# A change to a kernel

A Trainium2 kernel in raw Bass. Each change is traced through the code before it is run; then its result is given, and at the end why.

## The inputs

From the reference program:

~~~python
D_MODEL = 1024
BATCH = 1
SEQ = 2048
DEPTH = 1
GRID_W = 64
CTX_LEN = 256
RET_HEAD_DIM = 128
RET_WIDTH = D_MODEL // 2
RET_HEADS = RET_WIDTH // RET_HEAD_DIM
RET_CHUNK = 128
RET_EPS = 1e-5
ROPE_BASE = 10000.0
RWKV_HEAD_DIM = 64
RWKV_WIDTH = D_MODEL // 2
RWKV_HEADS = RWKV_WIDTH // RWKV_HEAD_DIM
DECAY_LORA = 64
ICLR_LORA = 64
GATE_LORA = 128
RWKV_EPS = 64e-5
N_EXPERTS = 16
EXPERT_FF = 1024
CAPACITY_FACTOR = 2
N_MOD = 6
NORM_EPS = 1e-6
STATE_SIZES = (RET_WIDTH, RET_WIDTH, RWKV_WIDTH, RWKV_WIDTH, DECAY_LORA, ICLR_LORA)
QUERY_SIZES = (RET_WIDTH, RET_WIDTH, RWKV_WIDTH, GATE_LORA, 2 * D_MODEL)
STATE_COLS = sum(STATE_SIZES)
IN_COLS = STATE_COLS + sum(QUERY_SIZES)
SHIFT_STATE_COLS = 2 * RWKV_WIDTH + DECAY_LORA + ICLR_LORA
SHIFT_QUERY_COLS = RWKV_WIDTH + GATE_LORA
SHIFT_COLS = SHIFT_STATE_COLS + SHIFT_QUERY_COLS
kernel_name = 'hybrid_retention_rwkv7_ecmoe_dit_layer'
_drawn_inputs = setup_inputs
def setup_inputs(seed: int = 0) -> dict:
    key = jax.random.key(seed)
    ks = iter(jax.random.split(key, 32))
    f32 = jnp.float32
    def nrm(shape, scale):
        return scale * jax.random.normal(next(ks), shape, f32)
    L, D = DEPTH, D_MODEL
    ret_init = jnp.log(-jnp.log1p(-(2.0 ** (-5.0 - jnp.arange(RET_HEADS, dtype=f32)))))
    return {
        'x': nrm((BATCH, SEQ, D), 1.0),
        'c': nrm((BATCH, D), 1.0),
        'ctx': nrm((BATCH, CTX_LEN, D), 1.0),
        'c_ctx': nrm((D,), 1.0),
        'w_mod': nrm((L, D, N_MOD * D), 0.5 * D ** -0.5),
        'b_mod': nrm((L, N_MOD * D), 0.02),
        'norm_g': 1.0 + nrm((L, 4, D), 0.05),
        'w_in': nrm((L, D, IN_COLS), D ** -0.5),
        'ret_log_decay': ret_init[None, None, :] + nrm((L, 2, RET_HEADS), 0.1),
        'ret_gn_g': 1.0 + nrm((L, RET_WIDTH), 0.05),
        'rwkv_mu': jax.random.uniform(next(ks), (L, 2, SHIFT_COLS), f32, 0.0, 0.5),
        'rwkv_k_k': 0.85 + nrm((L, RWKV_WIDTH), 0.05),
        'rwkv_k_a': 1.0 + nrm((L, RWKV_WIDTH), 0.05),
        'rwkv_r_k': nrm((L, RWKV_WIDTH), 0.1),
        'rwkv_w0': jax.random.uniform(next(ks), (L, 2, RWKV_WIDTH), f32, -6.0, 0.0),
        'rwkv_w2': nrm((L, 2, DECAY_LORA, RWKV_WIDTH), 0.5 * DECAY_LORA ** -0.5),
        'rwkv_a0': nrm((L, 2, RWKV_WIDTH), 0.1),
        'rwkv_a2': nrm((L, 2, ICLR_LORA, RWKV_WIDTH), ICLR_LORA ** -0.5),
        'rwkv_g2': nrm((L, GATE_LORA, RWKV_WIDTH), GATE_LORA ** -0.5),
        'rwkv_ln_g': 1.0 + nrm((L, RWKV_WIDTH), 0.05),
        'rwkv_ln_b': nrm((L, RWKV_WIDTH), 0.02),
        'w_br_ret': nrm((L, RET_WIDTH, D), RET_WIDTH ** -0.5),
        'w_br_rwkv': nrm((L, RWKV_WIDTH, D), RWKV_WIDTH ** -0.5),
        'w_out': nrm((L, D, D), D ** -0.5),
        'w_router': nrm((L, D, N_EXPERTS), D ** -0.5),
        'w_gate': nrm((L, N_EXPERTS, D, EXPERT_FF), D ** -0.5),
        'w_up': nrm((L, N_EXPERTS, D, EXPERT_FF), D ** -0.5),
        'w_down': nrm((L, N_EXPERTS, EXPERT_FF, D), EXPERT_FF ** -0.5),
    }
def setup_inputs(seed=0):
    import zlib
    import numpy as np
    out = dict(_drawn_inputs(seed))
    spreads = {}
    factors = {'rwkv_ln_b': 7.867, 'rwkv_a0': 3.592, 'rwkv_w2': 2.667}
    for name, (base, spread) in spreads.items():
        noise = np.random.default_rng([zlib.crc32(name.encode()), seed]).standard_normal(out[name].shape)
        drawn = base * np.exp(spread * noise) if base else spread * noise
        out[name] = jnp.asarray(drawn.astype(out[name].dtype))
    for name, factor in factors.items():
        out[name] = (out[name] * factor).astype(out[name].dtype)
    return out
~~~

## The kernel

This version passes the check below. Parts that the changes do not touch are left out, as marked.

~~~python
from contextlib import ExitStack
import numpy as np
import concourse.bass as bass
from concourse import mybir
F32 = mybir.dt.float32
F32R = mybir.dt.float32r
BF16 = mybir.dt.bfloat16
F16 = mybir.dt.float16
I32 = mybir.dt.int32
U32 = mybir.dt.uint32
ALU = mybir.AluOpType
ACT = mybir.ActivationFunctionType
AX = mybir.AxisListType
P = 128
D = 1024
KT = D // P
# ... lines 17 to 21 left out
WH, WD = 8, 64
# ... lines 23 to 33 left out
class Room:
# ... lines 35 to 48 left out
    def sb(self, name, shape, dt=F32):
        return self.stack.enter_context(self.nc.sbuf_tensor(f"{self.tag}__{name}", list(shape), dt))
    def ps(self, name, shape, dt=F32):
        return self.stack.enter_context(self.nc.psum_tensor(f"{self.tag}__{name}", list(shape), dt))
    def sem(self, name, start=None):
        self.sems.append((self.nc.alloc_semaphore(f"{self.tag}__{name}"), self.start if start is None else start))
# ... lines 55 to 98 left out
def rwkv_chunks(nc, T, hold):
    C, HC, NG, GH, LEV, B, LB = P, 64, 2, 4, 5, 4, 3
    SLABS = 2 * NT
    LAST = SLABS - 1
    with Room(nc, "rwc") as room:
        sb, sem = room.sb, room.sem
        ident = hold["ident"]
        ident2 = sb("ident2", [P, HC])
        ident2b = sb("ident2b", [P, HC], F16)
        ones32 = sb("ones32", [P, 32])
        quad = sb("quad", [P, 2, 4, HC])
        level = sb("level", [P, 2, LEV, HC])
        first = sb("first", [P, 2, HC])
        firstb = sb("firstb", [P, 2, HC], F16)
        scanm = sb("scanm", [P, 4, C])
        ways, both, bon = [[sb(f"{n}{u}", [P, m, 4, C]) for u in range(LB)] for n, m in (("ways", 3), ("both", 3), ("bon", 1))]
# ... lines 115 to 121 stand in the diff
        ATb, Tb, TTb, Xb, ErH, TTh = [sb(n, [P, NG, GH, HC], F16) for n in ("ATb", "Tb", "TTb", "Xb", "ErH", "TTh")]
        T32, TT32, ImT, Er = [sb(n, [P, NG, GH, HC]) for n in ("T32", "TT32", "ImT", "Er")]
        Gr = [sb(f"Gr{u}", [P, NG, GH, HC]) for u in range(2)]
        R, U, yo = [[sb(f"{n}{t}", [P, 4 * WD]) for t in range(2)] for n in ("R", "U", "yo")]
        TTm = sb("TTm", [P, NG, GH, HC])
        H = [sb(f"H{d}", [P, 4, WD]) for d in range(2)]
        Hb = [sb(f"Hb{d}", [P, 4, WD]) for d in range(2)]
        fl = sb("fl", [P, 2, 4])
        F = [sb(f"F{u}", [P, 2, 4, WD]) for u in range(B)]
        dl = [sb(f"dl{d}", [P, 4]) for d in range(2)]
# ... lines 132 to 144 stand in the diff
        const_in, scan_in, zero_ok, copy_ok = [sem(n) for n in ("const_in", "scan_in", "zero_ok", "copy_ok")]
        lds, lsg = [[sem(f"{n}{u}") for u in range(LB)] for n in ("lds", "lsg")]
        N = dict(m1=2, trm=3, bonm=1, t0m=2, xm=2 * LEV, tm=2 * LEV, ttm=LEV, em=2, gm=4, vm0=1, vm1=1, rhm0=1, rhm1=1, uum0=1, uum1=1, ym0=1, ym1=1, sm0=1, sm1=1,
                 m1d=4, xb0=2, tt0=2, xd=2 * LEV, ed=2, erc=2, gd=4, hadd0=1, hadd1=1, hup0=1, hup1=1,
                 scan=1, dd=1, dd2=1, fld=1, dld=1, betad=1, kappad=1,
                 atb=2, tbc=2 * LEV, ttc=LEV - 1, t32=2, tt32=1, eal=1, erho=1, ebk=1, fex=1, trc=3, bonc=1,
                 rhc0=1, rhc1=1, uc0=1, uc1=1, yc0=1, yc1=1, al=1, rho=1, imt=2, tth=1, tti=1)
        S = {n: sem(n) for n in N}
# ... lines 153 to 156 left out
        def at(name, j, k=None):
            return N[name] * j + (N[name] if k is None else k) + START
# ... lines 159 to 162 left out
        def _(sp):
            def swapped(t, src, landed, j):
                u = j % LB
                rows, out = src[:, ds(slab_at(j), C)].rearrange("(n p) t -> p n t", p=P), t[u][:, :, :, :].rearrange("p m q t -> p (m q) t")
                sp.dma_start(out[0:HC, :, :], rows[0:HC, :, :]).then_inc(landed[u], 16)
                for s in range(2):
                    sp.dma_start(out[HC:P, :, side(s)], rows[HC:P, :, side(1 - s)]).then_inc(landed[u], 16)
# ... lines 170 to 173 left out
            def load_bonus(j):
                sp.dma_start(ld[j % LB]["bon"], T["bon"][j % 2, :, ds(slab_at(j), C)].rearrange("(q p) t -> p q t", p=P)).then_inc(lds[j % LB], 16)
# ... lines 176 to 178 left out
            def store_rows(j, t):
                s = turn_of(j, t)
                sp.wait_ge(S[f"yc{t}"], at(f"yc{t}", j))
                heads = T["y"][j % 2, ds(slab_at(j) + HC * s, HC), :].rearrange("t (q e c) -> t e q c", q=4, e=2)
                for e in range(2):
                    sp.dma_start(heads[:, e, :, :], yo[t][side(e ^ s), :].rearrange("t (q c) -> t q c", q=4)).then_inc(y_out[t], 16)
# ... lines 185 to 191 left out
            for s in range(2):
                sp.dma_start(first[side(s), :, :], T["first"][0:HC, :, 0:HC]).then_inc(const_in, 16)
                sp.dma_start(quad[side(s), :, :, :], T["quad"][0:HC, :, :, 0:HC]).then_inc(const_in, 16)
                sp.dma_start(level[side(s), :, :, :], T["level"][0:HC, :, 0:LEV, 0:HC]).then_inc(const_in, 16)
# ... lines 196 to 234 left out
        def _(gp):
# ... lines 236 to 240 left out
            def carried(j):
# ... lines 242 to 248 left out
                elif j:
                    gp.wait_ge(S["rho"], at("rho", 0))
# ... lines 251 to 253 left out
                for e in range(2):
# ... lines 255 to 257 left out
                    gp.tensor_tensor(fl[side(e), 0, :], enter[:, :, s], dl[d][side(e), :], ALU.add)
                    last = gp.tensor_tensor(fl[side(e), 1, :], enter[:, :, o], leave[:, :, s], ALU.add)
                    ways.append(leave[:, :, o])
                last.then_inc(S["fld"], 1)
                gp.wait_ge(S["fld"], at("fld", j))
                for e in range(2):
                    last = gp.tensor_copy(dl[d][side(e), :], ways[e])
                last.then_inc(S["dld"], 1)
            def alpha(j):
                gp.wait_ge(lds[j % LB], 16 * NLD * (j // LB + 1) + START)
                gp.wait_ge(S["dld"], at("dld", j))
# ... lines 269 to 278 stand in the diff
                    gp.wait_ge(S["ed"], at("ed", j - 1, g + 1))
                gp.tensor_tensor(ImT[:, g, :, :], ident2[:, None, :].to_broadcast([P, GH, HC]), T32[:, g, :, :],
                                 ALU.subtract).then_inc(S["imt"], 1)
            def rounded_inverse(j):
# ... lines 283 to 285 left out
                gp.tensor_copy(TTh[:, :, :, :], TT32[:, :, :, :]).then_inc(S["tth"], 1)
                gp.tensor_tensor(TTm[:, :, :, :].rearrange("p g h c -> p (g h) c"), TT32[:, :, :, :].rearrange("p g h c -> p (g h) c"),
                                 ident2[:, None, :].to_broadcast([P, NG * GH, HC]), ALU.subtract).then_inc(S["tti"], 1)
# ... lines 289 to 301 left out
        def _(act):
            cp = lambda out, in_, n: act.activation(out, in_, ACT.Copy).then_inc(S[n], 1)
# ... lines 304 to 311 left out
            def scale_al(j):
                x1, s1, x2, s2 = scales(j)
                if j:
                    act.wait_ge(S["al"], at("al", j - 1))
                act.activation(e_al[:, :, :], x2[:, :, :], ACT.Exp, scale=s2).then_inc(S["eal"], 1)
            def scale_rho(j):
                x1, s1, x2, s2 = scales(j)
                if j:
                    act.wait_ge(S["rho"], at("rho", j - 1))
                act.activation(e_rho[:, :, :], x1[:, :, :], ACT.Exp, scale=-s1).then_inc(S["erho"], 1)
            def carry(j):
# ... lines 323 to 325 left out
                act.activation(F[j % B][:, :, :, :], fl[:, :, :, None].to_broadcast([P, 2, 4, WD]), ACT.Exp, scale=-DEC).then_inc(S["fex"], 1)
# ... lines 327 to 337 left out
            def bonus(j):
# ... lines 339 to 341 left out
                cp(bo[:, :], XB[0][:, 0:C], "bonc")
            def copies(l, j):
                for g in range(NG):
                    if l:
                        act.wait_ge(S["tm"], at("tm", j, 2 * (l - 1) + g + 1))
                    else:
                        act.wait_ge(S["t0m"], at("t0m", j, g + 1))
                    cp(Tb[:, g, :, :], h4(TP[g]), "tbc")
# ... lines 350 to 366 stand in the diff
                    if j:
                        act.wait_ge(S["em"], at("em", j - 1, g + 1))
                        act.wait_ge(S["imt"], at("imt", j - 1, g + 1))
                    cp(T32[:, g, :, :], h4(TP[g]), "t32")
                act.wait_ge(S["ttm"], at("ttm", j))
                if j:
                    act.wait_ge(S["gd"], at("gd", j - 1))
                    act.wait_ge(S["tth"], at("tth", j - 1))
                cp(TT32[:, :, :, :].rearrange("p g h c -> p (g h c)"), TTP[:, :], "tt32")
# ... lines 376 to 380 left out
            act.activation(ident2b[:, :], ident2[:, :], ACT.Copy).then_inc(copy_ok, 1)
            act.activation(firstb[:, :, :], first[:, :, :], ACT.Copy).then_inc(copy_ok, 1)
            for g in range(NG):
                coupling(0, g)
            for k in range(3):
                turned(0, k)
            bonus(0)
# ... lines 388 to 413 stand in the diff
                    copies(4, h)
                if prepare:
                    carry(n)
                if inverting:
# ... lines 418 to 420 left out
                if exists(h - 1):
                    outputs(h - 1, 0)
# ... lines 423 to 430 left out
        def _(ve):
            tt = ve.tensor_tensor
            def running(j):
                ve.wait_ge(lsg[j % LB], 16 * NSG * (j // LB + 1) + START)
                if j:
                    ve.wait_ge(S["dld"], at("dld", j - 1))
                ve.tensor_tensor_scan(L[:, :, :].rearrange("p q t -> p (q t)"), scanm[:, :, :].rearrange("p q t -> p (q t)"),
                                      ld[j % LB]["sg"][:, :, :].rearrange("p q t -> p (q t)"), 0.0, ALU.mult, ALU.add).then_inc(S["scan"], 1)
            def centred(j):
# ... lines 440 to 443 left out
                tt(halves(D), halves(L), halves(L)[:, :, :, 31:32].to_broadcast([P, 4, 2, HC]), ALU.subtract).then_inc(S["dd"], 1)
            def exclusive(j):
                ve.wait_ge(S["dd"], at("dd", j))
                tt(D2[:, :, :], D[:, :, :], ld[j % LB]["sg"][:, :, :], ALU.subtract).then_inc(S["dd2"], 1)
            def scaled_removal(j):
                ve.wait_ge(lds[j % LB], 16 * NLD * (j // LB + 1) + START)
# ... lines 450 to 452 left out
                tt(beta[:, :, :], ld[j % LB]["bb"][:, :, :], e_bk[:, :, :], ALU.mult).then_inc(S["betad"], 1)
            def scaled_keys(j):
                tt(kappa[:, :, :], ld[j % LB]["kd"][:, :, :], e_bk[:, :, :], ALU.mult).then_inc(S["kappad"], 1)
            def masked(j, z):
# ... lines 457 to 459 left out
                for o in range(2):
                    tt(BK[j % B][:, GH * z + o:GH * z + o + 3:2, :, :].rearrange("p q k c -> p q (k c)"),
                       MB[z][o][:, :].rearrange("p (q m) -> p q m", q=2),
                       quad[:, j % 2, :, :].rearrange("p k c -> p (k c)")[:, None, :].to_broadcast([P, 2, 4 * HC]), ALU.mult).then_inc(S["m1d"], 1)
            def seeds(j, g):
# ... lines 465 to 467 left out
                tt(Xb[:, g, :, :], ATb[:, g, :, :], firstb[:, j % 2, None, :].to_broadcast([P, GH, HC]), ALU.mult).then_inc(S["xb0"], 1)
                ve.wait_ge(S["xb0"], at("xb0", j, g + 1))
                tt(TTb[:, g, :, :], Xb[:, g, :, :], ident2b[:, None, :].to_broadcast([P, GH, HC]), ALU.add).then_inc(S["tt0"], 1)
            def levels(l, j):
                for g in range(NG):
                    ve.wait_ge(S["xm"], at("xm", j, 2 * l + g + 1))
                    tt(Xb[:, g, :, :], h4(XB[g]), level[:, j % 2, l, None, :].to_broadcast([P, GH, HC]), ALU.mult).then_inc(S["xd"], 1)
# ... lines 475 to 481 stand in the diff
            def refine(r, j, g):
# ... lines 483 to 489 stand in the diff
                ve.wait_ge(S[f"sm{t}"], at(f"sm{t}", j))
                tt(H[d][:, :, :], EB[:, 0:256].rearrange("p (q c) -> p q c", q=4), Hb[d][:, :, :], ALU.add).then_inc(S[f"hadd{t}"], 1)
                ve.wait_ge(S["fex"], at("fex", u))
                ve.wait_ge(S[f"hadd{t}"], at(f"hadd{t}", j))
                tt(Hb[d][:, :, :], H[d][:, :, :], F[u % B][:, k, :, :], ALU.mult).then_inc(S[f"hup{t}"], 1)
            ve.wait_ge(scan_in, 16 + START)
            for part in (running, centred, exclusive, scaled_removal, scaled_keys):
                part(0)
# ... lines 498 to 504 left out
            for h in range(SLABS + 2):
                n, inverting, prepare = h + 1, h < SLABS, h + 1 < SLABS
                if inverting:
                    levels(0, h)
                if exists(h - 1):
                    refine(1, h - 1, 0)
                    refine(1, h - 1, 1)
                if prepare:
                    centred(n)
                if inverting:
                    levels(1, h)
                if prepare:
                    exclusive(n)
                if inverting:
                    levels(2, h)
                if exists(h - 2) and exists(h):
                    state(h - 2, 1)
                if prepare:
                    scaled_removal(n)
                if inverting:
                    levels(3, h)
                if prepare:
                    scaled_keys(n)
                if inverting:
# ... lines 529 to 531 left out
                if exists(h - 1):
                    state(h - 1, 0)
# ... lines 534 to 546 left out
        def _(pe):
            mm = pe.matmul
            def pairs(j, z):
                u = j % B
                if z == 0:
                    for n in ("betad", "kappad", "al", "rho"):
# ... lines 553 to 555 left out
                elif j:
                    pe.wait_ge(S["t32"], at("t32", j - 1))
                for q in (2 * z, 2 * z + 1):
                    for k, src in enumerate((beta, kappa)):
                        for e in range(2):
# ... lines 561 to 567 stand in the diff
                    pe.wait_ge(lds[j % LB], 16 * NLD * (j // LB + 1) + START)
                    if j:
                        pe.wait_ge(S["tt32"], at("tt32", j - 1))
                else:
                    pe.wait_ge(S["m1d"], at("m1d", j, k))
                dst, src = ((TTP, ld[j % LB]["vS"]), (XB[0], beta), (XB[1], kappa))[k]
# ... lines 574 to 576 left out
            def bonus(j):
                pe.wait_ge(S["trc"], at("trc", j, 2))
                pe.wait_ge(lds[j % LB], 16 * NLD * (j // LB + 1) + START)
# ... lines 580 to 594 left out
            def couple(l, j):
                if l == 0:
                    pe.wait_ge(S["bonc"], at("bonc", j))
                    pe.wait_ge(S["trc"], at("trc", j, 3))
                for g in range(NG):
                    pe.wait_ge(S["tbc"], at("tbc", j, 2 * l + g + 1))
                    for h in range(GH):
                        for z in map(side, range(2)):
                            m = mm(h4(XB[g])[z, h, :], ATb[z, g, h, :], Tb[z, g, h, :], start=True, stop=True)
                    m.then_inc(S["xm"], 1)
            def double(l, j):
                for g in range(NG):
                    pe.wait_ge(S["xd"], at("xd", j, 2 * l + g + 1))
                    if l and g == 0:
                        pe.wait_ge(S["ttc"], at("ttc", j, l))
                    for h in range(GH):
                        for z in map(side, range(2)):
                            m = mm(h4(TP[g])[z, h, :], TTb[z, g, h, :], Xb[z, g, h, :], start=False, stop=l == LEV - 1, skip_group_check=True)
                    m.then_inc(S["tm"], 1)
                    for h in range(GH):
                        c = 256 * g + HC * h
                        for z in map(side, range(2)):
                            m = mm(TTP[z, c:c + HC], Xb[z, g, h, :], TTb[z, g, h, :], start=False, stop=l == LEV - 1, skip_group_check=True)
                m.then_inc(S["ttm"], 1)
            def errors(j, g):
                pe.wait_ge(S["t32"], at("t32", j, g + 1))
                if g == 0 and j:
                    pe.wait_ge(S["hadd0"], at("hadd0", j - 1))
                if g == 1 and j:
# ... lines 624 to 630 stand in the diff
                    pe.wait_ge(S["erc"], at("erc", j, g + 1))
                    pe.wait_ge(S["tth"], at("tth", j))
                else:
                    pe.wait_ge(S["gd"], at("gd", j, 2 * (r - 1) + g + 1))
# ... lines 635 to 654 stand in the diff
                if t:
                    pe.wait_ge(S["hup0"], at("hup0", j))
                elif j >= 2:
                    pe.wait_ge(S["hup1"], at("hup1", j - 2))
# ... lines 659 to 668 stand in the diff
                pe.wait_ge(S[f"rhc{t}"], at(f"rhc{t}", j))
# ... lines 670 to 677 stand in the diff
                pe.wait_ge(S[f"uc{t}"], at(f"uc{t}", j))
                pe.wait_ge(S["gd"], at("gd", j + t))
                if t == 0 and exists(j - 1) and exists(j + 1):
                    pe.wait_ge(S["hadd1"], at("hadd1", j - 1))
                for key, val in ((kappa_t[u], v_t[u]), (beta_t[u], U[t])):
# ... lines 683 to 697 stand in the diff
            pe.wait_ge(copy_ok, 2 + START)
            for z in range(2):
                pairs(0, z)
            for k in range(3):
                turn(0, k)
            bonus(0)
# ... lines 704 to 712 stand in the diff
                    refine(1, p, 0)
                    refine(1, p, 1)
# ... lines 715 to 737 stand in the diff
                    solve(p, 0)
                if inverting:
                    double(3, h)
                    couple(4, h)
                if exists(p):
                    state(p, 0)
                if inverting:
                    double(4, h)
                if prepare:
                    pairs(n, 0)
                if exists(p):
# ... lines 749 to 766 left out
def rwkv_mix(nc, T, hold, carry):
    NL, W, NB, NM, NS, NG, B = LAT // P, 512, LAT // 512, KT, 4, 4, 3
# ... lines 769 to 773 left out
    with Room(nc, "mix") as room:
        sb, sem = room.sb, room.sem
# ... lines 776 to 1029 left out
        def _(act):
# ... lines 1031 to 1054 left out
            def high(j, n):
# ... lines 1056 to 1061 left out
                act.activation(yh[j][:, :, :], raw[j][:, :, :], ACT.Copy).then_inc(y_hi[j], 1)
            def high_part(t):
                c = slice(t * P, (t + 1) * P)
                act.wait_ge(w_ok, t + 1 + START)
                act.activation(yh[1][:, :, c], raw[1][:, :, c], ACT.Copy).then_inc(y_hi[1] if t == 3 else y_part, 1)
            def w_high(j):
                act.wait_ge(w_in[j % NS], 16 * (j // NS + 1) + START)
                act.activation(wh[:, j // 4, j % 4, :], stage[j % NS], ACT.Copy).then_inc(w_hi, 1)
# ... lines 1070 to 1107 left out
        def _(pe):
# ... lines 1109 to 1124 left out
            def products(i):
# ... lines 1126 to 1131 left out
                for k in range(4):
                    if n == 0 and m == 0:
                        pe.wait_ge(w_lo, 4 * j + k + 1 + START)
                    mm = product(pe, acc[i % 4][:, :], (wh[:, j, k, c], wl[:, j, k, c]), (yh[j][:, k, :], yl[j][:, k, :]), k == 0, k == 3)
# ... lines 1136 to 1185 left out
def mixer_output(nc, T, top, hold):
    NL, NW = LAT // P, 6
    with Room(nc, "mxo") as room:
        sb, sem = room.sb, room.sem
# ... lines 1190 to 1204 left out
        part = room.ps("part", [P, 512])
# ... lines 1206 to 1375 left out
        def _(pe):
            def products(n, half):
# ... lines 1378 to 1383 left out
                for k in range(KT):
                    mm = product(pe, acc[u][:, c], (mh[u][:, k, :], ml[u][:, k, :]), (wh[:, k, c], wl[:, k, c]), k == 0, k == KT - 1)
                return mm
            def first_products():
                pe.wait_ge(m_lo, 1 + START)
                for k in range(KT):
                    pe.wait_ge(w_lo, k + 1 + START)
                    for half in range(2):
                        c = slice(half * 512, half * 512 + 512)
                        mm = product(pe, acc[0][:, c], (mh[0][:, k, :], ml[0][:, k, :]), (wh[:, k, c], wl[:, k, c]), k == 0, k == KT - 1)
# ... lines 1394 to 1436 left out
def choose(nc, T, top, first):
# ... lines 1438 to 1441 left out
    A, bits, ident, same, before, blocks, lanes, rep, slots = [top[n] for n in (
        "A", "bits", "ident", "same", "before", "blocks", "lanes", "rep", "slots")]
    raw, wh, wl, xg, offs, zero = [first[n] for n in ("raw", "wh", "wl", "xg", "offs", "zero")]
    with Room(nc, "cho") as room:
        sb, sem = room.sb, room.sem
# ... lines 1447 to 1493 left out
        def _(ve):
# ... lines 1495 to 1509 left out
            for i in range(ROUNDS):
# ... lines 1511 to 1518 left out
                for j in range(3):
                    last = ve.tensor_scalar(ge[:, j, :], A[:, :], f32(cand[:, j:j + 1]), 0.0, ALU.is_ge, ALU.add, accum_out=cnt[:, j:j + 1])
# ... lines 1521 to 1581 left out
        def _(pe):
# ... lines 1583 to 1599 left out
            for g in range(4):
                for h in range(2):
                    for s in range(8):
                        m = pe.matmul(res[:, g, :, :, :].rearrange("p q f l -> p q (f l)"), hot[:, 4 * h:4 * h + 4, :, 8 * g + s].rearrange("p q k -> p (q k)"),
                                      told[:, :, :, 4 * h:4 * h + 4, 8 * g + s].rearrange("p f l q -> p q (f l)"), start=(h == 0 and s == 0), stop=(h == 1 and s == 7),
                                      skip_group_check=True)
# ... lines 1606 to 1610 left out
def experts(nc, T, top, first):
# ... lines 1612 to 1615 left out
    with Room(nc, "exp", start=START) as room:
        sb, sem = room.sb, room.sem
        ident, slots = top["ident"], top["slots"]
        raw, wh, wl, xg, offs = [first[n] for n in ("raw", "wh", "wl", "xg", "offs")]
        w_in, added, right, x_in, w_hi, w_lo, lists_ok = [first[n] for n in ("w_in", "added", "right", "x_in", "w_hi", "w_lo", "lists_ok")]
# ... lines 1621 to 1706 left out
        def _(pe):
# ... lines 1708 to 1713 left out
            def turn_hidden(h, n):
                pe.wait_ge(hid_ok, n * 2 + (h + 1) + START)
                pe.wait_ge(h_lo, n * 2 + h + START)
                for m in range(4):
                    for t in range(2):
                        last = pe.transpose(tp[:, 2 * m + t, :], hv[:, t, m * P:(m + 1) * P], ident[:, :])
                last.then_inc(h_turned, 1)
            def token_rows(out, s, t, k0, k1, x_high, x_low):
                c = slice(t * P, (t + 1) * P)
                for k in range(k0, k1):
                    mm = product(pe, out[:, t, :], (x_high[:, k, c], x_low[:, k, c]), (wh[s][:, k, :], wl[s][:, k, :]), k == 0, k == 7)
# ... lines 1725 to 1730 left out
            def body(u, i, n):
                free = [(hid_ok, n * 2), (rows_ok, n * 2), (rows_ok, n * 2 + 1), (silu_ok, n * 2 + 1), (hid_ok, n * 2 + 1), (silu_ok, n * 2 + 2)]
                for j in range(NC):
# ... lines 1734 to 1736 left out
                    if j < 4:
                        for t in range(2):
                            if j == 0:
                                pe.wait_ge(x_lo, n * 2 + (t + 1) + START)
                            mm = token_rows(a, s, t, 0, 8, xh, xl)
# ... lines 1742 to 1744 left out
                    elif j == 4:
# ... lines 1746 to 1750 left out
                        for t in range(2):
                            mm = token_rows(a, s, t, 4, 8, hh, hl)
# ... lines 1753 to 1760 left out
        def _(act):
# ... lines 1762 to 1773 left out
            def body(u, i, n):
                for j in range(NC):
# ... lines 1776 to 1782 left out
                    def rows_of(half, t):
                        return act.activation(first["tab"][:, 2 * u + t, half * W:(half + 1) * W], acc[j % 3][:, t, :], ACT.Copy, scale=gsc[u][:, t:t + 1])
# ... lines 1785 to 1862 left out
    NL, B, W = LAT // (2 * P), 4, 2
    with Room(nc, "out") as room:
        sb, sem = room.sb, room.sem
# ... lines 1866 to 1880 left out
        both = lambda t: t[:, :, :].rearrange("p s d -> p (s d)")
# ... lines 1882 to 1930 left out
def project(nc, T, ident, pick, rowmod, scale, biasT, cond, weights, tokens, channels, modulation):
# ... lines 1932 to 1935 left out
    S = len(ORDER)
# ... lines 1937 to 1977 left out
    with Room(nc, "fro", start=0) as room:
        sb, sem = room.sb, room.sem
# ... lines 1980 to 1995 left out
        norm, kkn, gate, sg, av, kb = [[pool[:, 5664 + 513 * (2 * n + u):5664 + 513 * (2 * n + u) + 513] for u in range(2)] for n in range(6)]
# ... lines 1997 to 2022 left out
        tiled = {n: T[n].rearrange("(n p) t -> n p t", p=P) for n in ("kkn", "vS", "rS", "gT")}
# ... lines 2024 to 2089 left out
            for rows in (tiled["rS"], *turned_ways["bon"]):
# ... lines 2091 to 2111 left out
                        gp.dma_start(tiled[kind + "S"][p, :, at:at + end - j0], y).then_inc(y_out[i % 4], 16)
# ... lines 2113 to 2123 left out
                    gp.dma_start(tiled["kkn"][ORDER[t][3], :, at:at + end - j0], kkn[u][:, 0:end - j0]).then_inc(kkn_out[u], 16)
# ... lines 2125 to 2301 left out
        def _(pe):
# ... lines 2303 to 2310 left out
            def contracted(stat, mov, n):
                m = min(n, 512)
                mm = pe.matmul(rc[:, 0, 0:m], stat, mov[:, 0:m], start=True, stop=True)
                if n > 512:
                    mm = pe.matmul(rc[:, 1, 0:n - 512], stat, mov[:, 512:n], start=True, stop=True)
                mm.then_inc(summed, 1)
            def low_rank(t, kind):
# ... lines 2318 to 2323 left out
                for d in ((0, 1) if kind == "t" else (int(kind),)):
                    hi, lo = [w[:, d, p * P:(p + 1) * P] for w in (low_hi, low_lo)]
                    for i, (stat, mov) in enumerate(((hi, rank_hi), (lo, rank_hi), (hi, rank_lo))):
                        for x in range(2):
                            own = slice(64 * x, 64 * x + 64)
                            if kind == "t":
                                mm = pe.matmul(rc[:, x, d:d + 1], stat[own, :].bitcast(F32), mov[own, 512:513].bitcast(F32), start=i == 0, stop=i == 2)
                                continue
                            mm = pe.matmul(rc[:, x, 0:m], stat[own, :], mov[own, 0:m], start=i == 0, stop=i == 2)
# ... lines 2333 to 2353 left out
            for s in range(S + DRAIN):
                if s < S:
# ... lines 2356 to 2363 left out
                    for k in range(KT):
                        mm = product(pe, acc[s % 3][:, 0:n], (wh[s % 3][:, k, :], wl[s % 3][:, k, :]), (hi[:, k, 0:n], lo[:, k, 0:n]),
# ... lines 2366 to 2554 left out
def retention(nc, T, hold, carry):
    C, NB = P, 8
# ... lines 2557 to 2559 left out
    with Room(nc, "ret") as room:
        sb, sem = room.sb, room.sem
# ... lines 2562 to 2671 left out
        def _(act):
# ... lines 2673 to 2683 left out
            def values(i):
                act.wait_ge(v_turned, i + 1 + START)
                act.activation(vt[:, back[i], :], vpa[i % 2], ACT.Copy).then_inc(vt_ok, 1)
# ... lines 2687 to 2752 left out
        def _(ve):
# ... lines 2754 to 2784 left out
            def state(i):
                ve.wait_ge(made, i + 1 + START)
                if i:
                    ve.wait_ge(Rb_ok, i + START)
                for q in range(2):
                    ins = ve.scalar_tensor_tensor(slot(i)[:, q, :], slot(i - 1)[:, q, :], whole[:, 1, q:q + 1], rpa[i % 2][:, q * 256:(q + 1) * 256],
                                                  ALU.mult, ALU.add)
                ins.then_inc(Rb_ok, 1)
# ... lines 2793 to 2880 left out
        def _(pe):
            mm = pe.matmul
# ... lines 2883 to 2909 left out
            def state(i):
                pe.wait_ge(ktb_ok, i + 1 + START)
                pe.wait_ge(vt_ok, i + 1 + START)
                if i >= 2:
                    pe.wait_ge(Rb_ok, i - 1 + START)
                outer(rpa[i % 2], kt[i % 2], back[i]).then_inc(made, 1)
# ... lines 2916 to 2948 left out
            def outputs(n):
                u = n % 2
                pe.wait_ge(s_ok, n - 1 + START)
                pe.wait_ge(qf_ok, n - 1 + START)
                pe.wait_ge(qb_ok, n - 1 + START)
                pe.wait_ge(Rf_ok, n + START)
                if n > 2:
                    pe.wait_ge(os_ok, n - 2 + START)
                else:
                    pe.wait_ge(vt_ok, NT + START)
                out = lambda q, j: o_p[:, j, q * RD:(q + 1) * RD]
                for j in range(2):
                    for q in range(2):
                        mm(out(q, j), Sm[u][:, (2 * j + q) * C:(2 * j + q + 1) * C], vt[:, n, (2 * q + j) * RD:(2 * q + j + 1) * RD],
                           start=(q == 0), stop=False, skip_group_check=True)
                for q in range(2):
                    for a in range(2):
                        for x, st in ((qf[u], Rf[u][:, q * 256:(q + 1) * 256]), (qb[u], Rb[:, n, q, :])):
                            for j in range(2):
                                r = slice(64 * j, 64 * j + 64)
                                m = mm(out(q, j), x[r, (2 * q + a) * C:(2 * q + a + 1) * C], st[r, a * RD:(a + 1) * RD], start=False,
                                       stop=(a == 1 and x is qb[u]), skip_group_check=True)
                m.then_inc(o_made, 1)
# ... lines 2972 to 3036 left out
    out.update(quad=quad, level=level, first=first)
# ... lines 3038 to 3121 left out
~~~

## The check

Each version is built for the chip and then run in the instruction-level simulator with its race detector on. The run must end, and the outputs must be finite and agree with the reference within bounds. A version can fail by a data race, a semaphore race, a deadlock, NaN or inf, wrong values, a read of memory that it has not written, or a refusal by the build. The simulator fills memory that was never written with NaN and refuses most reads of bytes that still belong to an earlier tile.

## Change 1, to the kernel above

~~~diff
--- before.py
+++ after.py
@@ -115,7 +115,7 @@
         ld = [{n: t[u][:, m, :, :] for t, ns in ((ways, ("sg", "bb", "kd")), (both, ("kkn", "rS", "vS")), (bon, ("bon",))) for m, n in enumerate(ns)}
               for u in range(LB)]
         L, D, D2, e_bk, e_rho, e_al = [sb(n, [P, 4, C]) for n in ("L", "D", "D2", "e_bk", "e_rho", "e_al")]
-        AR = [sb(f"AR{u}", [P, 4, 2, C]) for u in range(B)]
+        AR = [sb(f"AR{u}", [P, 4, 2, 2, HC]) for u in range(B)]
         beta, kappa = [sb(n, [P, 4, C]) for n in ("beta", "kappa")]
         BK = [sb(f"BK{u}", [P, WH, 4, HC]) for u in range(B)]
         beta_t, kappa_t, v_t = [[sb(f"{n}{u}", [P, HALF]) for u in range(B)] for n in ("beta_t", "kappa_t", "v_t")]
@@ -132,13 +132,14 @@
         bo = sb("bo", [P, C])
         XB, TP = [[room.ps(f"{n}{g}", [P, 512]) for g in range(NG)] for n in ("XB", "TP")]
         TTP, EB = [room.ps(n, [P, 512]) for n in ("TTP", "EB")]
-        PB = [room.ps(f"PB{t}", [P, 512]) for t in range(2)]
-        MB, RB = (XB, TP), (EB, PB[0])
+        QB = [room.ps(f"QB{x}", [P, 2, 256]) for x in range(2)]
+        MB, RB = (XB, TP), (EB[:, 0:256], QB[1][:, 0, :])
         f4 = lambda b: b[:, :].rearrange("p (h c) -> p h c", h=4)
         h4 = lambda b: b[:, 0:256].rearrange("p (h c) -> p h c", h=4)
+        rb4 = lambda b: b.rearrange("p (h c) -> p h c", h=4)
         halves = lambda a: a[:, :, :].rearrange("p q (s c) -> p q s c", s=2)
         side = lambda s: slice(HC * s, HC * s + HC)
-        part = lambda k, q: slice(256 * k + WD * q, 256 * k + WD * q + WD)
+        part = lambda q: slice(WD * q, WD * q + WD)
         head = lambda q, e: slice(P * q + WD * e, P * q + WD * e + WD)
         turn_of = lambda j, t: t if j % 2 == 0 else 1 - t
         exists = lambda j: 0 <= j < SLABS
@@ -269,10 +270,10 @@
                 gp.wait_ge(S["eal"], at("eal", j))
                 if j >= B:
                     gp.wait_ge(S["rhm1"], at("rhm1", j - B))
-                gp.tensor_tensor(AR[j % B][:, :, 0, :], ld[j % LB]["kkn"][:, :, :], e_al[:, :, :], ALU.mult).then_inc(S["al"], 1)
+                gp.tensor_tensor(AR[j % B][:, :, :, 0, :], halves(ld[j % LB]["kkn"]), halves(e_al), ALU.mult).then_inc(S["al"], 1)
             def rho(j):
                 gp.wait_ge(S["erho"], at("erho", j))
-                gp.tensor_tensor(AR[j % B][:, :, 1, :], ld[j % LB]["rS"][:, :, :], e_rho[:, :, :], ALU.mult).then_inc(S["rho"], 1)
+                gp.tensor_tensor(AR[j % B][:, :, :, 1, :], halves(ld[j % LB]["rS"]), halves(e_rho), ALU.mult).then_inc(S["rho"], 1)
             def residue(j, g):
                 gp.wait_ge(S["t32"], at("t32", j, g + 1))
                 if j:
@@ -350,17 +351,21 @@
                 if l:
                     act.wait_ge(S["ttm"], at("ttm", j, l))
                     cp(TTb[:, :, :, :].rearrange("p g h c -> p (g h c)"), TTP[:, :], "ttc")
+            def rows_of(out, k, t, n):
+                for x in range(2):
+                    last = act.activation(out[side(x), :], QB[x][side(k), t, :], ACT.Copy)
+                last.then_inc(S[n], 1)
             def right_side(j, t):
                 act.wait_ge(S[f"rhm{t}"], at(f"rhm{t}", j))
-                cp(R[t][:, :], PB[t][:, 0:256], f"rhc{t}")
+                rows_of(R[t], 0, t, f"rhc{t}")
             def solved(j, t):
                 act.wait_ge(S[f"uum{t}"], at(f"uum{t}", j))
-                cp(U[t][:, :], PB[t][:, 0:256], f"uc{t}")
+                rows_of(U[t], 0, t, f"uc{t}")
             def outputs(j, t):
                 act.wait_ge(S[f"ym{t}"], at(f"ym{t}", j))
                 if j:
                     act.wait_ge(y_out[t], 32 * j + START)
-                cp(yo[t][:, :], PB[t][:, 256:512], f"yc{t}")
+                rows_of(yo[t], 1, t, f"yc{t}")
             def inverses(j):
                 for g in range(NG):
                     act.wait_ge(S["tm"], at("tm", j, 2 * LEV - 1 + g))
@@ -388,26 +393,26 @@
             copies(0, 0)
             for h in range(SLABS + 2):
                 n, inverting, prepare = h + 1, h < SLABS, h + 1 < SLABS
-                if exists(h - 2):
-                    right_side(h - 2, 1)
                 if inverting:
                     copies(1, h)
                 if exists(h - 2):
-                    solved(h - 2, 1)
+                    right_side(h - 2, 1)
                 if prepare:
                     scale_bk(n)
+                if exists(h - 2):
+                    solved(h - 2, 1)
                 if inverting:
                     copies(2, h)
+                if exists(h - 2):
+                    outputs(h - 2, 1)
                 if prepare:
                     scale_al(n)
+                if inverting:
+                    copies(3, h)
                 if exists(h - 1):
                     right_side(h - 1, 0)
-                if inverting:
-                    copies(3, h)
                 if prepare:
                     scale_rho(n)
-                if exists(h - 2):
-                    outputs(h - 2, 1)
                 if exists(h - 1):
                     solved(h - 1, 0)
                 if inverting:
@@ -475,7 +480,7 @@
             def errors(j, g):
                 ve.wait_ge(S["em"], at("em", j, g + 1))
                 ve.wait_ge(S["imt"], at("imt", j, g + 1))
-                tt(Er[:, g, :, :], h4(RB[g]), ImT[:, g, :, :], ALU.add).then_inc(S["ed"], 1)
+                tt(Er[:, g, :, :], rb4(RB[g]), ImT[:, g, :, :], ALU.add).then_inc(S["ed"], 1)
             def rounded_error(j, g):
                 ve.wait_ge(S["ed"], at("ed", j, g + 1))
                 ve.tensor_copy(ErH[:, g, :, :], Er[:, g, :, :]).then_inc(S["erc"], 1)
@@ -483,7 +488,7 @@
                 ve.wait_ge(S["gm"], at("gm", j, 2 * r + g + 1))
                 if r == 1:
                     ve.wait_ge(S["tti"], at("tti", j))
-                tt(Gr[j % 2][:, g, :, :], h4(RB[g]), (TTm if r == 1 else TT32)[:, g, :, :], ALU.add).then_inc(S["gd"], 1)
+                tt(Gr[j % 2][:, g, :, :], rb4(RB[g]), (TTm if r == 1 else TT32)[:, g, :, :], ALU.add).then_inc(S["gd"], 1)
             def state(j, t):
                 d = j % 2
                 u, k = (j, 1) if t == 0 else (j + 2, 0)
@@ -561,7 +566,7 @@
                             for s in range(2):
                                 c = 256 * (q % 2) + 128 * k
                                 m = mm(MB[z][s][side(e ^ s), c:c + 128].rearrange("p (a c) -> p a c", a=2), src[side(e), q, side(e ^ s)],
-                                       AR[u][side(e), q, :, side(e ^ s)], start=True, stop=True)
+                                       AR[u][side(e), q, e ^ s, :, :], start=True, stop=True)
                 m.then_inc(S["m1"], 1)
             def turn(j, k):
                 if k == 0:
@@ -624,7 +629,7 @@
                     pe.wait_ge(S["yc0"], at("yc0", j - 1))
                 for h in range(GH):
                     for z in map(side, range(2)):
-                        m = mm(h4(RB[g])[z, h, :], BK[j % B][z, GH * g + h, 0, :], T32[z, g, h, :], start=True, stop=True)
+                        m = mm(rb4(RB[g])[z, h, :], BK[j % B][z, GH * g + h, 0, :], T32[z, g, h, :], start=True, stop=True)
                 m.then_inc(S["em"], 1)
             def refine(r, j, g):
                 if r == 0:
@@ -635,20 +640,21 @@
                 left, right = (Er, Gr[j % 2]) if r else (ErH, TTh)
                 for h in range(GH):
                     for z in map(side, range(2)):
-                        m = mm(h4(RB[g])[z, h, :], left[z, g, h, :], right[z, g, h, :], start=True, stop=True)
+                        m = mm(rb4(RB[g])[z, h, :], left[z, g, h, :], right[z, g, h, :], start=True, stop=True)
                 m.then_inc(S["gm"], 1)
             def values(j, t):
                 u, s = j % B, turn_of(j, t)
-                if t == 0:
-                    pe.wait_ge(S["gd"], at("gd", j))
+                if t:
+                    pe.wait_ge(S["yc0"], at("yc0", j))
+                    if exists(j + 1):
+                        pe.wait_ge(S["gd"], at("gd", j + 1))
                 elif j:
                     pe.wait_ge(S["yc1"], at("yc1", j - 1))
                 for q in range(4):
-                    for k in range(2):
-                        for x in range(2):
-                            r = side(x)
-                            m = mm(PB[t][r, part(k, q)], BK[u][r, 2 * q + s, 2 + k, :], v_t[u][r, head(q, x ^ s)], start=(q == 0 and k == 0), stop=False,
-                                   skip_group_check=True)
+                    for x in range(2):
+                        r = side(x)
+                        m = mm(QB[x][:, t, part(q)], BK[u][r, 2 * q + s, 2:4, :].rearrange("p k c -> p (k c)"), v_t[u][r, head(q, x ^ s)],
+                               start=q == 0, stop=False, skip_group_check=True)
                 m.then_inc(S[f"vm{t}"], 1)
             def from_state(j, t):
                 u, s = j % B, turn_of(j, t)
@@ -659,10 +665,9 @@
                 if s:
                     pe.wait_ge(S[f"vm{t}"], at(f"vm{t}", j))
                 for q in range(4):
-                    for k in range(2):
-                        for e in range(2):
-                            m = mm(PB[t][side(e ^ s), part(k, q)], AR[u][side(e), q, k, side(e ^ s)], Hb[j % 2][side(e), q, :], start=False, stop=False,
-                                   skip_group_check=True)
+                    for e in range(2):
+                        m = mm(QB[e ^ s][:, t, part(q)], AR[u][side(e), q, e ^ s, :, :].rearrange("p k c -> p (k c)"), Hb[j % 2][side(e), q, :],
+                               start=False, stop=False, skip_group_check=True)
                 m.then_inc(S[f"rhm{t}"], 1)
             def solve(j, t):
                 s = turn_of(j, t)
@@ -670,8 +675,8 @@
                 pe.wait_ge(S["gd"], at("gd", j))
                 for q in range(4):
                     n = 2 * q + s
-                    for r in map(side, range(2)):
-                        m = mm(PB[t][r, part(0, q)], Gr[j % 2][r, n // GH, n % GH, :], R[t][r, part(0, q)], start=False, stop=True, skip_group_check=True)
+                    for x, r in enumerate(map(side, range(2))):
+                        m = mm(QB[x][side(0), t, part(q)], Gr[j % 2][r, n // GH, n % GH, :], R[t][r, part(q)], start=False, stop=True, skip_group_check=True)
                 m.then_inc(S[f"uum{t}"], 1)
             def state(j, t):
                 u, s = j % B, turn_of(j, t)
@@ -683,15 +688,15 @@
                     for q in range(4):
                         for e in range(2):
                             r = side(e ^ s)
-                            m = mm(EB[side(e), part(0, q)], key[r, head(q, e)], val[r, part(0, q) if val is U[t] else head(q, e)],
+                            m = mm(EB[side(e), part(q)], key[r, head(q, e)], val[r, part(q) if val is U[t] else head(q, e)],
                                    start=(val is not U[t] and q == 0), stop=val is U[t], skip_group_check=True)
                 m.then_inc(S[f"sm{t}"], 1)
             def outputs(j, t):
                 u, s = j % B, turn_of(j, t)
                 pe.wait_ge(S[f"uc{t}"], at(f"uc{t}", j))
                 for q in range(4):
-                    for r in map(side, range(2)):
-                        m = mm(PB[t][r, part(1, q)], BK[u][r, 2 * q + s, 1, :], U[t][r, part(0, q)], start=False, stop=True, skip_group_check=True)
+                    for x, r in enumerate(map(side, range(2))):
+                        m = mm(QB[x][side(1), t, part(q)], BK[u][r, 2 * q + s, 1, :], U[t][r, part(q)], start=False, stop=True, skip_group_check=True)
                 m.then_inc(S[f"ym{t}"], 1)
             pe.wait_ge(const_in, 16 * NCONST + START)
             pe.wait_ge(zero_ok, 1 + START)
@@ -704,9 +709,6 @@
             inverse_seed(0)
             for h in range(SLABS + 2):
                 p, n, inverting, prepare = h - 1, h + 1, h < SLABS, h + 1 < SLABS
-                if exists(h - 2):
-                    values(h - 2, 1)
-                    from_state(h - 2, 1)
                 if inverting:
                     couple(0, h)
                 if exists(p):
@@ -715,23 +717,25 @@
                 if inverting:
                     double(0, h)
                 if exists(h - 2):
+                    values(h - 2, 1)
+                    from_state(h - 2, 1)
+                if inverting:
+                    couple(1, h)
+                if exists(h - 2):
                     solve(h - 2, 1)
                 if inverting:
-                    couple(1, h)
-                if exists(p):
-                    values(p, 0)
+                    double(1, h)
+                if exists(h - 2):
+                    outputs(h - 2, 1)
                 if inverting:
-                    double(1, h)
+                    couple(2, h)
                 if exists(h - 2) and exists(h):
                     state(h - 2, 1)
                 if inverting:
-                    couple(2, h)
+                    double(2, h)
                 if exists(p):
+                    values(p, 0)
                     from_state(p, 0)
-                if inverting:
-                    double(2, h)
-                if exists(h - 2):
-                    outputs(h - 2, 1)
                 if inverting:
                     couple(3, h)
                 if exists(p):
~~~

### Trace

1. The hunks in order.
   - `AR` goes from `[P, 4, 2, C]` to `[P, 4, 2, 2, HC]` (4 slots, same bytes).
   - PSUM `PB0`, `PB1` become `QB0`, `QB1`, each `[P, 2, 256]`. `RB[1]` moves to `QB[1][:, 0, :]`, `rb4` is new, and `part` loses `k`.
   - GpSimd `alpha`/`rho` write the new `AR` layout.
   - ACT gains `rows_of`, two copies per result with one increment, used for R, U and yo.
   - The ACT order inside a trip changes.
   - DVE `errors`/`refine` read through `rb4`.
   - PE `pairs` reads `AR[..., e ^ s, :, :]`.
   - PE `values`, `from_state`, `solve` and `outputs` target `QB[x]`. The waits of `values` change.
   - `state` changes only in the form of `part`.
   - The PE order changes: the t=1 chain starts after `double(0, h)`, and `values(p, 0)` moves after `double(2, h)`.

2. PSUM space. XB0, XB1, TP0, TP1, TTP, EB, QB0 and QB1 make 8 banks. `[P, 2, 256]` fp32 is 2048 bytes per partition, exactly one bank. SBUF does not grow.

3. AR layout. `halves(ld["kkn"])` is `[P, 4, 2, 64]`, and so is `AR[:, :, :, 0, :]` (steps 256, 128, 1). Three free dims are already used in `centred`. Element (q, half s, kind k, c) now holds what old `[q, k, 64s+c]` held. `pairs` reads half `e ^ s` as `[64, 2, 64]`, the same values as old `[q, :, side(e^s)]`. In `from_state` the slice is 128 contiguous elements, alpha then rho. Slot reuse is guarded by `rhm1(j - B)`, incremented by the last printed reader, `from_state(j-4, 1)`. For n = h+1 that is slab h-3, done one trip earlier.

4. Does the arithmetic land in the right rows? `values` uses stationary `BK[u][r, 2q+s, 2:4, :]`, K=64 and M=128. Output rows 0-63 are the k=0 product and rows 64-127 the k=1 product, 64 columns at `part(q)`. Old code put k=0 in columns 0:256 of rows `side(x)` and k=1 in 256:512. `from_state` sends operand side e to `QB[e ^ s]`, as the old output side `e ^ s`. `solve` adds to `QB[x][side(0)]` and `outputs` to `QB[x][side(1)]`. `rows_of(R[t], 0, ...)` copies `QB[x][side(0), t]` to `R[t][side(x)]`, and yo takes `side(1)`. Every mapping agrees with the old one. The copies shift partitions by 64 in some cases, input and output each being a 64-row half. The Trainium skill states no bar to that for ScalarE.

5. Written bits. The PSUM page says a starting matmul clears the bits of the whole bank over the quadrants it writes. Both turns now share each QB bank, so could `start=q == 0` of one turn wipe the other's open group? For h=5: `values(3,1)`, `from_state(3,1)`, `solve(3,1)`, `outputs(3,1)`, then `values(4,0)`, `from_state(4,0)`, `solve(4,0)`. `outputs(4,0)` is in left-out lines, but `values(4,1)` at h=6 waits `yc0(4)`, which needs it. The groups never overlap. Inside a group, q=0 clears all four quadrants, writing columns 0:64; q=1..3 find clear bits and overwrite. Later adds find them set.

6. `RB[1]` is in the bank too, and `errors`/`refine` use `start=True`. `errors(h, 1)` waits `yc0(h-1)`, so turn 0 of h-1 is finished. Turn 1 of h-2 was finished before `values(h-1, 0)`, which waits `yc1(h-2)`. No open group is cleared. The last users are `refine(1, h-1, 1)` at the next trip, before `values(h-2, 1)` in PE order.

7. Bank conflicts with DVE reading `QB[1]`. `values(j, 1)` waits `gd(j+1)`, all four additions for slab h-1, so DVE has left the bank. For j=LAST nothing follows, and `solve(LAST, 0)` already waited `gd(LAST)`. For t=0 the old `gd(j)` wait is gone. With j≥1, `yc1(j-1)` implies `values(j-1, 1)`, which waited `gd(j)`. With j=0 there is no wait at all. Can `values(0, 0)` at h=1 hit DVE's read for `refine(1, 0, 1)`? PE first runs `double(1, 1)`, which waits `xd(1, 2*1+g+1)`. DVE increments that in `levels(1, 1)`, issued after both `refine(1, 0, g)`. The VectorE queue is strict FIFO and the next op starts once the pipe is empty, so that increment implies the reads ended. `double(2, 1)` waits on a still later one. It closes without the removed wait.

8. Bank conflicts with ACT. ACT reads both QB banks in `right_side`, `solved` and `outputs`. After `rhm` PE's next QB write is `solve`, which waits `rhc`; after `uum` it is `outputs`, which waits `uc`; after `ym1` it is `values(p, 0)`, which waits `yc1`; after `ym0` it is `errors(h, 1)` or `values(p, 1)`, each waiting `yc0`. The increment sits on the second of two ACT copies in a FIFO queue, so it covers the first. PE work between those points writes XB, TP, TTP or EB.

9. Row tiles. Unordered writes from different row tiles of one tiling mode into one bank × quadrant collide. `values` has rows `side(x)` writing `QB[x]`, separate banks. `from_state` with s=0 keeps row half e on `QB[e]`. With s=1 it crosses, and `if s: pe.wait_ge(vm)` settles the earlier writes. `solve` follows `rhc`, `outputs` follows `uc`. `refine` on `RB[1]` uses row half z for output half z, disjoint quadrants, and is complete before `values` by step 7.

10. Deadlock, middle trip h=5.
   - PE issues `double(0,5)`; ACT `copies(1,5)` needs only that and feeds `couple(1,5)`.
   - `values(3,1)` needs `gd(4)`; DVE does it after `levels(0,5)`, with `refine(1,4)` already issued by PE. `from_state(3,1)` needs `hup0(3)`, from trip 4.
   - ACT `right_side(3,1)` then feeds `solve(3,1)`. `scale_bk(6)` waits for `exclusive(6)`, which DVE reaches after `levels(1,5)`, fed by `couple(1,5)`, which PE issues before `solve(3,1)`.
   - ACT `solved(3,1)` follows; PE reaches `double(1,5)` and `outputs(3,1)`. ACT `copies(2,5)` needs `double(1,5)`, already ahead of `outputs`.
   - PE `couple(2,5)`, then `state(3,1)` needing `uc1(3)` and `gd(4)`. DVE runs `levels(2,5)` then state.
   - ACT `outputs(3,1)` precedes `scale_al(6)` and `copies(3,5)`; `values(4,0)` gets `yc1(3)`.
   - `copies(3,5)` needs `double(2,5)`, issued before `values(4,0)`. `right_side(4,0)` comes next and `solve(4,0)` follows `couple(3,5)`.
   - `state(4,0)` waits `hadd1(3)`, available after DVE's state. No cycle.

11. Ends. h=0 has no chains. h=1 has only turn 0 of slab 0. At h=SLABS, `values(LAST-1, 1)` waits `gd(LAST)`, supplied by `refine(1, LAST)` before it. At h=SLABS+1 only turn 1 of LAST remains and `yc0(LAST)` is available.

12. Data reuse. `v_t` and `BK` of slab h-2 are now read later in trip h, but the writers prepare slab h+1, whose slot last held h-3. `Hb` for slab h-2 is rewritten by DVE after `sm1(h-2)`, later in PE order than `from_state(h-2, 1)`. U and R are rewritten after `uum`/`rhm`, which follow the prior PE readers. Left-out lines could mention `PB` or the old `part`; nothing printed does.

13. Weighing. No fault was found. The riskiest new access is `values(0, 0)` writing `QB[1]` without a `gd` wait, closed by `pe.wait_ge(S["xd"], at("xd", j, 2 * l + g + 1))` in `double(1, 1)`. The forecast is a pass, with residual doubt on the unseen lines.

Verdict before the run: it passes the check (chance of passing: 86 in 100).

### Result

The version passed the check.

## Why change 1 passed

A near version failed with a data race:

~~~text
PsumBankConflict: PSUM bank conflict (core 0): DVE READ(rwc__EB) and the earlier PE WRITE(rwc__EB) both use PSUM bank 5, partitions 0-31, and nothing orders them: the earlier instruction is PE instruction #5909 and engine DVE is only synchronized with PE instructions through #5894.
Prior Instruction I-20014 :  PE Matmult out=[dt.float32@rwc__EB_set+448:[[512, 64], [1, 64]]] in=[dt.float32@rwc__T32_set+448:[[512, 64], [1, 64]], dt.float32@rwc__BK0_set+1792:[[2048, 64], [1, 64]]] start_tensor_calc=True stop_tensor_calc=True tile_size=(64, 64) tile_position=(0, 0) 
[cut]
~~~

From that version to this one (the hunks that bear on the fault; 4 others are left out):

~~~diff
--- before.py
+++ after.py
@@ -134,5 +134,5 @@
         TTP, EB = [room.ps(n, [P, 512]) for n in ("TTP", "EB")]
         QB = [room.ps(f"QB{x}", [P, 2, 256]) for x in range(2)]
-        MB, RB = (XB, TP), (EB[:, 0:256], EB[:, 256:512])
+        MB, RB = (XB, TP), (EB[:, 0:256], QB[1][:, 0, :])
         f4 = lambda b: b[:, :].rearrange("p (h c) -> p h c", h=4)
         h4 = lambda b: b[:, 0:256].rearrange("p (h c) -> p h c", h=4)
@@ -626,4 +626,6 @@
                 if g == 0 and j:
                     pe.wait_ge(S["hadd0"], at("hadd0", j - 1))
+                if g == 1 and j:
+                    pe.wait_ge(S["yc0"], at("yc0", j - 1))
                 for h in range(GH):
                     for z in map(side, range(2)):
@@ -643,8 +645,10 @@
             def values(j, t):
                 u, s = j % B, turn_of(j, t)
-                if t == 0:
-                    pe.wait_ge(S["gd"], at("gd", j))
-                if j:
-                    pe.wait_ge(S[f"yc{t}"], at(f"yc{t}", j - 1))
+                if t:
+                    pe.wait_ge(S["yc0"], at("yc0", j))
+                    if exists(j + 1):
+                        pe.wait_ge(S["gd"], at("gd", j + 1))
+                elif j:
+                    pe.wait_ge(S["yc1"], at("yc1", j - 1))
                 for q in range(4):
                     for x in range(2):
~~~

The easiest place to break was the refinement pair. PE issues `errors(j, 0)` and then `errors(j, 1)`, and the second has no printed wait on DVE's read of the first result. What keeps this right is `MB, RB = (XB, TP), (EB[:, 0:256], QB[1][:, 0, :])`: the two groups lie in different banks.

The near version had `EB[:, 256:512]` as the second half, in EB's own 2 KiB bank. Its message names a PE write at `EB_set+448` from `T32_set+448` and `BK0_set+1792`. That is g=1, h=3: 256+192 and 7·256, the last head of `errors(j, 1)`. The DVE read is likely that of `errors(j, 0)`, ordered only after the g=0 products. The rule is the PSUM page's: two engines may not use one bank and quadrant at once, even at disjoint columns.

Moving the group into `QB[1]` makes it share with the chain. The printed orders include `pe.wait_ge(S["yc0"], at("yc0", j - 1))` before `errors(j, 1)`, the `gd` wait of slab `j + 1` in `values(j, 1)`, and `yc1` in `values(j, 0)`.

The trace in hindsight. The forecast was right. Steps 5 to 8 decided it by following `QB[1]` through its users. No step asks why groups 0 and 1 need separate banks, which is what the near version broke; step 6 treats only written bits.

Step 7 is false in "the next op starts once the pipe is empty": the VectorE page says a next op that is not held starts earlier. The strict queue and the `xd` wait remain, and the simulator found no conflict there; chip timing is not run.

Step 10 (scale_bk), step 11 and step 12 rest partly on left-out lines. The pass settles, for the simulator, the doubt about leftover uses of `PB` and the partition-shifting copies.

To carry over. When two PSUM results that PE and DVE handle in turn are placed, check by bank and quadrant rather than column: the second product must not share the bank and quadrant of a first whose read it does not wait for, unless that read waits for the second product too. If it moves to another bank, check the waits against every user of that bank.
